# A change to a kernel

A Trainium2 kernel in Tile. Each change is traced through the code before it is run; then its result is given, and at the end why.

## The inputs

From the reference program:

~~~python
D_MODEL = 1024
BATCH = 1
SEQ = 256
DEPTH = 1
CHUNK = 64
CONV_DIM = D_MODEL
CONV_WIDTH = 31
GLA_HEADS = 4
GLA_DK = D_MODEL // 2
GLA_DV = D_MODEL
GLA_HK = GLA_DK // GLA_HEADS
GLA_HV = GLA_DV // GLA_HEADS
GATE_RANK = 16
GATE_TAU = 16.0
N_GROUPS = 8
EXPERTS_PER_GROUP = 8
N_EXPERTS = N_GROUPS * EXPERTS_PER_GROUP
TOP_K = 2
D_EXPERT = D_MODEL // 2
MOE_BLOCK = 128
LN_EPS = 1e-5
RMS_EPS = 1e-6
DEEPNORM_ALPHA = (2.0 * DEPTH) ** 0.25
DEEPNORM_BETA = (8.0 * DEPTH) ** -0.25
IN_SPLITS = (CONV_DIM, CONV_DIM, GLA_DK, GLA_DK, GLA_DV, GLA_DV, GATE_RANK, D_MODEL, D_MODEL)
D_IN_PROJ = sum(IN_SPLITS)
PLE_DIM = 256
EPS = 1e-6
LRU_WIDTH = 1024
LRU_BLOCKS = 8
LRU_BLOCK = LRU_WIDTH // LRU_BLOCKS
LRU_CONV = 4
LRU_C = 8.0
N_HEADS = 8
HEAD_DIM = 128
N_KV_HEADS = 2
GROUP = N_HEADS // N_KV_HEADS
ATTN_WIDTH = N_HEADS * HEAD_DIM
KV_WIDTH = N_KV_HEADS * HEAD_DIM
IDX_HEADS = 8
IDX_DIM = 64
TOPK_MAX = 256
Q_BLOCK = 128
N_BUCKETS = 32
MAX_DISTANCE = 128
D_FF = 3072
def setup_inputs(seed=0):
    out = dict(first_inputs(seed))
    for name, value in second_inputs(seed + 1).items():
        if name != "x":
            out[name + "_2"] = value
    return out
def setup_inputs(seed=0):
    import zlib
    import numpy as np
    out = dict(_drawn_inputs(seed))
    spreads = {}
    factors = {'b_in': 3.885,
     'conv_b': 3.681,
     'conv_ln_g': 2.86,
     'conv_ln_b': 5.34,
     'b_conv_out': 4.132,
     'b_gate_up': 3.554,
     'gla_norm_g': 3.708,
     'b_router_group': 6.873,
     'b_router_expert': 7.423,
     'lru_conv_b_2': 4.165,
     'lru_ba_2': 64.0,
     'lru_bx_2': 43.147,
     'q_norm_2': 8.0,
     'k_norm_2': 8.0,
     'ffn_conv_b_2': 8.0,
     'ple_norm_2': 7.568}
    for name, (base, spread) in spreads.items():
        noise = np.random.default_rng([zlib.crc32(name.encode()), seed]).standard_normal(out[name].shape)
        drawn = base * np.exp(spread * noise) if base else spread * noise
        out[name] = __import__('jax').numpy.asarray(drawn.astype(out[name].dtype))
    for name, factor in factors.items():
        out[name] = (out[name] * factor).astype(out[name].dtype)
    return out
~~~

## The kernel

This version passes the check below. Parts that the changes do not touch are left out, as marked.

~~~python
import math
from contextlib import ExitStack
import numpy as np
import concourse.bass as bass
import concourse.tile as tile
from concourse import mybir
F32 = mybir.dt.float32
F32R = mybir.dt.float32r
I32 = mybir.dt.int32
U32 = mybir.dt.uint32
AF = mybir.ActivationFunctionType
ALU = mybir.AluOpType
AX = mybir.AxisListType
PSUM = bass.MemoryType.PSUM
T = 256
D = 1024
P = 128
KC = D // P
NT = T // P
# ... lines 20 to 23 left out
N_EXP = 64
CAP = 32
# ... lines 26 to 52 left out
NVEC = _pack(VEC, [
# ... lines 54 to 56 left out
    ("q_norm", 1), ("k_norm", 1), ("fconv_w", 72), ("fconv_b", 24), ("ln1_b", 8), ("ln1_g", 8), ("mix_norm", 8),
])
NROW = _pack(ROW, [
    ("b_k", 512), ("b_v", 1024), ("b_out", 1024),
    ("ln1_g", 1024), ("ln1_b", 1024), ("ln2_g", 1024), ("ln2_b", 1024),
    ("ffn_norm", 1024), ("ple_norm", 1024), ("b_rt", 72),
])
NCON = _pack(CON, [("ident", 128), ("sl", 128), ("su", 128), ("cind", 2), ("iota", 64), ("causal", 128), ("buck", 384)])
# ... lines 65 to 69 left out
def consts():
# ... lines 71 to 75 left out
    put("ident", np.eye(P))
# ... lines 77 to 88 left out
def layout(inp):
# ... lines 90 to 92 left out
    out["x"] = np.ascontiguousarray(x.reshape(NT, P, D).transpose(1, 0, 2)).reshape(P, NT * D)
# ... lines 94 to 114 left out
    wm = np.empty((N_EXP, 6, P, 2, 1024), np.float32)
    wm[:, 0:4, :, :, 0:512] = g["w1"][0].reshape(N_EXP, 4, 2, P, 512).transpose(0, 1, 3, 2, 4)
    wm[:, 0:4, :, :, 512:1024] = g["w3"][0].reshape(N_EXP, 4, 2, P, 512).transpose(0, 1, 3, 2, 4)
    wm[:, 4:6] = g["w2"][0].reshape(N_EXP, 4, P, 2, 512).transpose(0, 3, 2, 1, 4).reshape(N_EXP, 2, P, 2, 1024)
    out["wm"] = wm.reshape(N_EXP, 6, P, 2048)
    w2 = g["w_in_2"][0]
    lx, lg, qq, kk, vv, qi, ki, wi, ga, gb = np.split(w2, np.cumsum([1024, 1024, 1024, 256, 256, 512, 64, 8, 1024])[:9], axis=1)
# ... lines 122 to 128 left out
    out["w2"] = np.concatenate(parts, 0)
    w = np.concatenate([ki, wi], 1)
    out["wsm2"] = np.ascontiguousarray(w.reshape(KC, P, -1).transpose(1, 0, 2)).reshape(P, -1)
    wab = np.concatenate([g["lru_wa_2"][0], g["lru_wx_2"][0]], 0)
    out["wab"] = np.ascontiguousarray(wab.transpose(1, 0, 2)).reshape(P, 16 * P)
    pT = g["p_2"][0, 0].T.reshape(2, P, T).transpose(1, 0, 2).reshape(P, 2 * T)
    wp = g["w_ple_proj_2"][0].reshape(2, P, 2, 512).transpose(2, 1, 0, 3).reshape(2, P, D)
    out["wpp"] = np.ascontiguousarray(np.concatenate([wp, np.stack([pT, pT])], 2))
    out["rel"] = np.ascontiguousarray(g["rel_bias_2"])
    vec = {
# ... lines 139 to 144 left out
        "fconv_w": g["ffn_conv_w_2"][0], "fconv_b": g["ffn_conv_b_2"][0], "ln1_b": g["ln1_b"][0], "ln1_g": g["ln1_g"][0], "mix_norm": g["mix_norm_2"][0],
    }
    out["vec"] = np.ascontiguousarray(np.concatenate([_pcol(vec[n]) for n in VEC], 1))
    row = {
# ... lines 149 to 151 left out
        "ffn_norm": g["ffn_norm_2"][0], "ple_norm": g["ple_norm_2"][0],
# ... lines 153 to 157 left out
class Part:
    def __init__(self, ts, i):
        self.ts, self.i = ts, i
    def __getitem__(self, at):
        p, k, t = at
# ... lines 163 to 169 left out
class Builder:
    def __init__(self, tc, I, ctx):
        self.tc, self.nc, self.I = tc, tc.nc, I
# ... lines 173 to 175 left out
        self.after, self.ready, self.held = None, [], []
# ... lines 177 to 180 left out
        self.ring = pool(name="ring", bufs=N_RING[0])
        self.small = pool(name="small", bufs=2)
        self.psum = pool(name="psum", bufs=8, space=PSUM)
# ... lines 184 to 187 left out
        self.x1 = self.cpool.tile([P, NT, D], F32, tag="x1", name="x1")
        self.pa, self.pb = pool(name="pa", bufs=1), pool(name="pb", bufs=1)
        self.gain = self.cpool.tile([P, D], F32, tag="gain", name="gain")
# ... lines 191 to 193 left out
    def t(self, pool, shape, tag, dt=F32, bufs=None):
        kw = {} if bufs is None else {"bufs": bufs}
        return pool.tile(shape, dt, tag=tag, name=self.nm(tag), **kw)
# ... lines 197 to 201 left out
    def c(self, name):
        o, n = CON[name]
        return self.con[:, o:o + n]
    def row(self, pool, name, tag=None, n=None, bufs=None):
        o, w = ROW[name]
        t = self.t(pool, [P, w], tag or name, bufs=bufs)
        self.nc.sync.dma_start(t, self.I["row"][0:1, o:o + w].to_broadcast([P, w]))
        return t
    def spread_row(self, t, name):
        nc = self.nc
        o, w = ROW[name]
        nc.scalar.dma_start(t[0:1, :], self.I["row"][0:1, o:o + w])
        def part(c):
            ps = self.ps()
# ... lines 216 to 223 stand in the diff
        self.nc.sync.dma_start(w, src)
        return w
    def next_w(self):
        self.wi += 1
        if self.ready:
            return self.ready.pop(0)
        return self.load(self.W[self.wi - 1])
    def pump(self, n=None):
        if n is None:
# ... lines 233 to 239 left out
    def split(self, src, shape, pool, tag="hl"):
        nc = self.nc
        hi = self.t(pool, shape, tag + "h", F32R, bufs=3)
        lo = self.t(pool, shape, tag + "l", F32R, bufs=2)
        n = 2 if self.wi == 1 else 1
        lo_after, self.lo_after = self.lo_after, None
        def late(i):
            r = self.after[i] if self.after is not None else lo_after if i else None
            return self.tc.issue_after(r.ins) if r is not None else ExitStack()
        for i in range(n):
            ks = slice(i * shape[1] // n, (i + 1) * shape[1] // n)
            with late(0):
                nc.scalar.copy(hi[:, ks], src[:, ks])
            with late(1):
                nc.vector.tensor_tensor(lo[:, ks], src[:, ks], hi[:, ks].bitcast(F32), ALU.subtract)
        self.pump(self.npump)
        return hi, lo
    def weights(self, k):
        v = lambda a: a.rearrange("p (k c) -> p k c", k=k)
        if self.held:
            hi, lo = self.held.pop(0)
# ... lines 261 to 271 stand in the diff
    def proj_T(self, n, xh, xl, evac, j0=0):
        nc = self.nc
        for j in range(j0, j0 + n):
            whole = self.wi in self.whole
            fresh = bool(self.held)
            if not whole:
                hi, lo = self.weights(8)
            ps = self.ps().rearrange("p (m t) -> p m t", m=2)
            if whole:
                w = self.next_w().rearrange("p (k c) -> p k c", k=8)
# ... lines 282 to 289 left out
            for m in range(2):
                o = ps[:, m, :]
                ms = slice(m * P, (m + 1) * P)
                hh = [(hi, xh, k) for k in range(8)]
                hl = [(hi, xl, k) for k in range(8)]
                lh = [(lo, xh, k) for k in range(8)]
                seq = hh + lh + hl if fresh else [p for q in zip(hh, hl) for p in q] + lh
                for i, (w, y, k) in enumerate(seq):
# ... lines 298 to 301 left out
    def proj_cat(self, j, xh, xl, evac):
        nc = self.nc
        if self.held:
            return self.proj_T(1, xh, xl, evac, j)
        hi, lo = self.weights(8)
        e = self.t(self.cat, [P, 2, T], "e")
        for m in range(2):
            ps = self.ps()
            ms = slice(m * P, (m + 1) * P)
            for k in range(8):
                nc.tensor.matmul(ps, hi[:, k, ms], xh.both(k), start=(k == 0), stop=(k == 7), skip_group_check=True)
            o = ps[:, :T]
            for k in range(8):
                nc.tensor.matmul(o, lo[:, k, ms], xh[:, k, :], start=False, stop=(k == 7), skip_group_check=True)
            if m == 0:
                self.pump(self.npump)
            nc.scalar.copy(e[:, m, :], ps[:, T:])
            nc.vector.tensor_tensor(e[:, m, :], o, e[:, m, :], ALU.add)
        evac(j, e)
    def proj_tok(self, nk, xh, xl, evac, ahead=False):
        nc = self.nc
        pss = [self.ps() for _ in range(NT)]
        for kg in range(nk):
            hi, lo = self.weights(4)
            for t in range(NT):
                ts = slice(t * P, (t + 1) * P)
                for i in range(4):
                    k = 4 * kg + i
                    nc.tensor.matmul(pss[t], xh[:, k, ts], hi[:, i, :], start=(k == 0), stop=False)
                    nc.tensor.matmul(pss[t], xl[:, k, ts], hi[:, i, :], start=False, stop=False)
                for i in range(4):
                    k = 4 * kg + i
                    nc.tensor.matmul(pss[t], xh[:, k, ts], lo[:, i, :], start=False, stop=(k == 4 * nk - 1))
                if t == 0:
                    self.pump(self.npump)
                    if ahead and kg == nk - 1:
                        self.split_ahead()
        for t in range(NT):
            evac(t, pss[t])
# ... lines 341 to 347 left out
    def norm_gain(self, st, t, y, out, g):
# ... lines 349 to 353 left out
        for c in range(2):
            cs = slice(c * 512, (c + 1) * 512)
            r = nc.vector.scalar_tensor_tensor(out[:, cs], y[c], mv[:, 0:1], g[:, cs], ALU.subtract, ALU.mult)
        return rs, r
    def norm_end(self, out, rs, b):
        for c in range(2):
            cs = slice(c * 512, (c + 1) * 512)
            self.nc.vector.scalar_tensor_tensor(out[:, cs], out[:, cs], rs, b[:, cs], ALU.mult, ALU.add)
    def setup(self):
        nc, I = self.nc, self.I
# ... lines 364 to 366 left out
        self.xt = self.t(self.ring, [P, KC, T], "w")
        w = self.t(self.ring, [P, 2048], "w")
        for h in range(2):
            hs = slice(4 * h, 4 * h + 4)
            nc.sync.dma_start(self.xt[:, hs, :], I["xT"].rearrange("p (k t) -> p k t", k=KC)[:, hs, :])
            nc.sync.dma_start(w[:, h * 1024:(h + 1) * 1024], I["w1"][0][:, h * 1024:(h + 1) * 1024])
        self.ready += [w, self.load(I["w1"][1])]
        self.wsm = self.t(cp, [P, KC, 88], "wsm")
        self.rel = self.t(cp, [32, 8], "rel")
        nc.sync.dma_start(self.wsm, I["wsm"].rearrange("p (k c) -> p k c", k=KC))
        nc.sync.dma_start(self.vec, I["vec"])
        nc.sync.dma_start(self.con, I["con"])
        nc.sync.dma_start(self.rel, I["rel"])
        o, n = ROW["b_rt"]
        self.b_rt = self.t(cp, [P, n], "b_rt")
        nc.sync.dma_start(self.b_rt[0:1, :], I["row"][0:1, o:o + n])
    def block1(self):
        nc, I, tc = self.nc, self.I, self.tc
        self.W, self.wi = I["w1"], 0
        ident = self.c("ident")
        with ExitStack() as es:
            self.hl = es.enter_context(tc.tile_pool(name="hl1", bufs=3, side="right"))
            late = es.enter_context(tc.tile_pool(name="late", bufs=2, side="right"))
            front = es.enter_context(ExitStack())
            self.moe_ctx = ExitStack()
            s = self.s1 = self.moe_ctx.enter_context(tc.tile_pool(name="s1", bufs=5))
            self.g8 = self.moe_ctx.enter_context(tc.tile_pool(name="g8", bufs=4))
# ... lines 394 to 397 left out
            def q4(shape):
                if not rest:
                    w = self.t(self.g8, [P, 2, 1024], "w")
# ... lines 401 to 405 left out
            xh, xl = s8([P, KC, T], F32R), s8([P, KC, T], F32R)
            for h in range(2):
                hs = slice(4 * h, 4 * h + 4)
                nc.scalar.copy(xh[:, hs, :], xtv[:, hs, :])
                nc.vector.tensor_tensor(xl[:, hs, :], xtv[:, hs, :], xh[:, hs, :].bitcast(F32), ALU.subtract)
            gup = self.t(g4, [P, 513], "gup")
            nc.sync.dma_start(gup, I["gup"])
# ... lines 413 to 430 left out
            def dec1():
                for t in range(NT):
                    ps = self.ps()
                    lps.append(ps)
# ... lines 435 to 437 left out
            def dec2():
                nc.scalar.activation(ed, ed, AF.Ln, bias=1.0)
                for t in range(NT):
                    nc.vector.scalar_tensor_tensor(la[:, t, :], lps[t], 0.0, ed[:, t, :], ALU.min, ALU.subtract)
# ... lines 442 to 455 left out
            acc = self.t(self.pa, [P, 8, T], "w")
# ... lines 457 to 465 left out
            pa = {}
            def ev_g(j, o):
                sg = e2([P, 2, T])
                for i in range(2):
                    m = 2 * j + i
                    nc.scalar.activation(sg[:, i, :], o[:, i, :], AF.Sigmoid, bias=self.v("b_g", m))
                    nc.vector.scalar_tensor_tensor(u[:, m, :], pa[j][:, i, :], self.v("b_a", m), sg[:, i, :], ALU.add, ALU.mult)
                self.bg += [lambda m=m, k=k: tap(m, k) for k in reversed(range(CW)) for m in (2 * j, 2 * j + 1)]
            for i in range(4):
                self.proj_T(1, xh, xl, pa.__setitem__, i)
                self.proj_T(1, xh, xl, ev_g, i)
# ... lines 477 to 481 left out
            self.proj_tok(2, xh, xl, ev_k)
# ... lines 483 to 487 left out
            self.proj_T(2, xh, xl, ev_q)
# ... lines 489 to 494 left out
            self.proj_T(4, xh, xl, ev_r)
            vt = self.x1
            bv = self.row(self.pb, "b_v", "w")
            for c in range(2):
                cs = slice(c * 512, (c + 1) * 512)
                self.proj_tok(2, xh, xl, lambda t, o: nc.vector.tensor_tensor(vt[:, t, cs], o, bv[:, cs], ALU.add))
            oh, ol = self.t(late, [P, 8, T], "m", F32R), self.t(late, [P, 8, T], "m", F32R)
            states, pso, rso = [], {}, {}
            def state(t, hp):
                if hp == 0:
                    states.extend([q4([P, 4, 256]) for _ in range(2)])
                pss = [self.ps() for _ in range(2)]
                for i in range(2):
                    h = 2 * hp + i
                    for b in range(2):
                        r = b * 64
                        nc.tensor.matmul(pss[b][:, i * 256:(i + 1) * 256], kt[r:r + 64, t, h * P:(h + 1) * P],
                                         vt[r:r + 64, t, h * 256:(h + 1) * 256], start=True, stop=True, tile_position=(r, 0))
                for b in range(2):
                    n = 2 * t + b
                    st, ps = states[n], pss[b]
                    if n == 0:
                        nc.scalar.copy(st[:, 2 * hp:2 * hp + 2, :], ps.rearrange("p (i v) -> p i v", i=2))
# ... lines 518 to 538 left out
            def outT(t, hp):
# ... lines 540 to 544 left out
                for i in range(4):
                    nc.tensor.transpose(ps[:, i * P:(i + 1) * P], og[:, i * P:(i + 1) * P], ident)
# ... lines 547 to 553 left out
            def gate(b0):
# ... lines 555 to 559 left out
                self.proj_T(4, xh, xl, ev)
                return sg
            self.early = [self.load(I["wm"][0, 0], s), self.load(I["wm"][0, 1], self.pb)]
# ... lines 563 to 575 left out
            self.early += [self.load(I["wm"][0, 2 + j], p) for j, p in enumerate((s, s, self.g8))]
            mh, ml = self.t(late, [P, 8, T], "m", F32R), self.t(late, [P, 8, T], "m", F32R)
            def ev_c(j, o):
# ... lines 579 to 585 left out
                nc.scalar.copy(mh[:, js, :], sv)
                nc.vector.tensor_tensor(ml[:, js, :], sv, mh[:, js, :].bitcast(F32), ALU.subtract)
            self.proj_T(4, zh, zl, ev_c)
            self.early.append(self.load(I["wm"][0, 5], self.pa))
# ... lines 590 to 592 left out
            nc.sync.dma_start(x1, I["x"].rearrange("p (t d) -> p t d", t=NT))
            self.load_gain("b_out")
            for t in range(NT):
                nc.vector.scalar_tensor_tensor(x1[:, t, :], x1[:, t, :], ALPHA, self.gain, ALU.mult, ALU.add)
            self.load_gain("ln1_b")
            nc.scalar.mul(self.gain, self.gain, ALPHA)
# ... lines 599 to 604 left out
            def rbias0():
# ... lines 606 to 609 left out
                nc.scalar.copy(self.b_rt[0:1, :], ps[0:1, :72])
            def rbias1():
                ps = self.ps()
                nc.tensor.matmul(ps[:, :72], self.ones[0:1, :], self.b_rt[0:1, :], start=True, stop=True)
                nc.scalar.copy(self.b_rt, ps[:, :72])
# ... lines 615 to 617 left out
            def rcenter():
# ... lines 619 to 622 left out
                nc.vector.scalar_tensor_tensor(wr, ps[:, :72].rearrange("p (o n) -> p o n", o=1).to_broadcast([P, KC, 72]), -1.0 / D, wr,
                                               ALU.mult, ALU.add)
            pl = []
            def xT(c, t):
                ps = self.ps()
                ts = slice(t * P, (t + 1) * P)
                for i in range(4):
                    f = 4 * c + i
                    nc.tensor.transpose(ps[:, i * P:(i + 1) * P], x1[:, t, f * P:(f + 1) * P], ident)
                nc.scalar.copy(x1T[:, 4 * c:4 * c + 4, ts], ps.rearrange("p (i t) -> p i t", i=4))
            def logits(c, t):
                if c == 0:
                    pl.append(self.ps())
# ... lines 636 to 653 left out
            with tc.issue_after(r.ins):
                for t in range(NT):
                    for c in range(2):
                        nc.tensor.matmul(self.acc[t][c], ident, self.gain[:, c * 512:(c + 1) * 512], start=True, stop=True)
# ... lines 658 to 660 left out
    def conv_norm(self, acc, s8, q4, g4, zs):
# ... lines 662 to 676 left out
        def n1b():
            ps = self.ps()
            nc.tensor.matmul(ps[:, :T], self.ones, red[0], start=True, stop=True)
            nc.scalar.mul(mean, ps[:, :T], 1.0 / D)
            pv.extend([self.ps(), self.ps()])
        def n2(h):
            hs = slice(4 * h, 4 * h + 4)
            nc.vector.tensor_tensor(acc[:, hs, :], acc[:, hs, :], bc(mean), ALU.subtract)
# ... lines 685 to 687 left out
        def n3():
# ... lines 689 to 691 left out
            for t in range(NT):
                rs = self.t(self.small, [P, 1], "crs")
                self.rpow(rs, pv[t][:, 0:1], 1.0 / D, LN_EPS)
                nc.vector.tensor_scalar(diag[:, t, :], self.c("ident"), rs, None, ALU.mult)
        def n3b():
            ps = self.ps()
            nc.tensor.matmul(ps[:, :T], self.ones, diag.rearrange("p t c -> p (t c)"), start=True, stop=True)
            rstd.append(ps[:, :T])
            zs.extend([s8([P, 8, T], F32R), s8([P, 8, T], F32R)])
        def n4(h):
# ... lines 702 to 706 left out
            nc.scalar.copy(zh[:, hs, :], acc[:, hs, :])
            nc.vector.tensor_tensor(zl[:, hs, :], acc[:, hs, :], zh[:, hs, :].bitcast(F32), ALU.subtract)
        n1()
        self.fg += [n1b, lambda: n2(0), lambda: n2(1), n3, n3b, lambda: n4(0), lambda: n4(1)]
    def route(self, q, sel, ind):
        nc = self.nc
        ident = self.c("ident")
        nc.scalar.copy(sel[:, 0, :], self.c("su"))
        nc.scalar.copy(sel[:, 1, :], self.ones)
        room = [0]
        def sm(shape):
# ... lines 718 to 720 left out
            for i, d in enumerate(shape[:1:-1]):
# ... lines 722 to 730 left out
        last = lambda a: a.rearrange("p (t o) -> p t o", o=1).to_broadcast(B8)
# ... lines 732 to 735 left out
        nc.vector.tensor_tensor(oh, gl, last(gm), ALU.is_equal)
        nc.vector.scalar_tensor_tensor(oh, oh, -100.0, io8, ALU.mult, ALU.add)
        nc.vector.tensor_reduce(im, oh, AX.X, ALU.min)
        nc.vector.tensor_tensor(oh, oh, last(im), ALU.is_equal)
# ... lines 740 to 757 left out
        ps = self.ps()
# ... lines 759 to 766 left out
        def weights():
            v1, v2 = v8[:, :, 0:1].rearrange("p t o -> p (t o)"), v8[:, :, 1:2].rearrange("p t o -> p (t o)")
            nc.vector.tensor_tensor(d, v2, v1, ALU.subtract)
            nc.vector.tensor_tensor(ex, gl, last(gm), ALU.subtract)
            nc.scalar.activation(d, d, AF.Exp)
            nc.scalar.activation(ex, ex, AF.Exp)
            nc.vector.tensor_tensor(e1, el, last(v1), ALU.is_equal)
            nc.vector.tensor_scalar(od, d, 1.0, -1.0, ALU.subtract, ALU.mult)
            nc.vector.tensor_tensor(e1, e1, last(od), ALU.mult)
            nc.vector.tensor_tensor(e1, e1, last(d), ALU.add)
# ... lines 777 to 780 left out
            nc.vector.tensor_tensor(e1, e1, last(w1), ALU.mult)
# ... lines 782 to 786 left out
    def residual(self, ln):
        nc = self.nc
        g, y = ln[:, 0:D], ln[:, D:2 * D]
        def part(t):
            nc.vector.scalar_tensor_tensor(y, self.x1[:, t, :], ALPHA, g, ALU.mult, ALU.mult)
            for c in range(2):
                nc.tensor.matmul(self.acc[t][c], self.c("ident"), y[:, c * 512:(c + 1) * 512], start=False, stop=True,
                                 skip_group_check=True)
        return [lambda t=t: part(t) for t in range(NT)]
    def gather(self, G, xg, ne, e0=0):
        nc = self.nc
        cs, n = slice(e0 * CAP, ne * CAP), (ne - e0) * CAP
        def part(k):
            ps = self.ps()
            for t in range(NT):
                nc.tensor.matmul(ps[:, :n], self.x1[:, t, k * P:(k + 1) * P], G[:, t, cs], start=(t == 0), stop=(t == NT - 1))
            if k % 2:
                nc.scalar.activation(xg[:, k, cs], ps[:, :n], AF.Identity, bias=self.v("ln1_b", k), scale=self.v("ln1_g", k))
            else:
                nc.vector.tensor_scalar(xg[:, k, cs], ps[:, :n], self.v("ln1_g", k), self.v("ln1_b", k), ALU.mult, ALU.add)
        return [lambda k=k: part(k) for k in range(KC)]
    def expert(self, wts, xg, c0, ys, r0, q, fill=None, rest=None, pre=()):
        nc = self.nc
        fill = list(fill or [])
        def more(r):
            if fill:
                with self.tc.issue_after(r.ins):
# ... lines 814 to 817 left out
        pa = self.ps()
        for k in range(KC):
            for f in pre[k + 2:k + 3]:
                f()
            w = wts[k // 2][:, (k % 2) * 1024:(k % 2 + 1) * 1024]
            for j in range(4):
                r = nc.tensor.matmul(pa[j * 32:(j + 1) * 32, :256], xg[:, k, c0:c0 + CAP], w[:, j * 256:(j + 1) * 256],
# ... lines 825 to 828 left out
        nc.scalar.activation(h, pa[0:64, :256], AF.Silu)
        nc.vector.tensor_tensor(h, h, pa[64:128, :256], ALU.mult)
        pt = self.ps()
        for i in range(2):
            nc.tensor.transpose(pt[:, i * 64:(i + 1) * 64], h[:, i * P:(i + 1) * P], self.c("ident")[0:64, 0:64])
        hT = self.t(q, [P, 2, 2, CAP], "hT")
        nc.vector.tensor_copy(hT, pt[:, 0:128].rearrange("p (i a c) -> p i a c", i=2, a=2))
        for c in range(2):
            py = [self.ps() for _ in range(2)]
            for k in range(4):
                w = wts[4 + c][:, k * 512:(k + 1) * 512]
# ... lines 840 to 842 left out
            for j in range(4):
                eng = nc.scalar.copy if j % 2 else nc.vector.tensor_copy
# ... lines 845 to 848 left out
    def combine(self, WT, ys, rows=P):
        def part(c, t):
            self.nc.tensor.matmul(self.acc[t][c], WT[:rows, t * P:(t + 1) * P], ys[:rows, c * 512:(c + 1) * 512],
                                  start=False, stop=True, skip_group_check=True)
        return [lambda c=c, t=t: part(c, t) for c in range(2) for t in range(NT)]
    def moe(self):
        nc, tc = self.nc, self.tc
        wm = self.I["wm"]
        with ExitStack() as es:
# ... lines 858 to 865 left out
            weights = self.route(self.t(s, [P, D], "ys"), sel, self.t(s, [P, T], "WT", F32R)[:, 0:P].rearrange("p (t e) -> p t e", t=NT))
            rk, wt = self.rk, self.wt
            iota = self.c("iota")
            turn = [self.s1, self.pb, self.s1, self.s1, self.g8, self.pa] + [self.ring2] * N_RING[1] + [self.g8] * 3 \
                + [self.s1] + [self.ring] * N_RING[0] + [ring3] * N_RING[2] + [self.s1]
            self.nl = 6
            n3, first = [0], {i: self.t(ring3, [P, 2048], f"w{i}", bufs=1) for i in range(N_RING[2])}
            def load(src):
                if self.early:
                    return self.early.pop(0)
                pool = turn[self.nl % len(turn)]
                self.nl += 1
                if pool is self.pa and e >= 59:
                    pool = ring3
                if pool is ring3:
                    i = RING3[n3[0] % N_RING[2]]
                    n3[0] += 1
                    w = first.pop(i) if i in first else self.t(ring3, [P, 2048], f"w{i}", bufs=1)
                    nc.sync.dma_start(w, src)
                    return w
                return load(src) if pool is self.pb and self.rb is not None else self.load(src, pool)
            self.rb = None
            for g in range(16):
# ... lines 889 to 901 left out
                if g < 15:
                    WT, ys = self.t(s, [P, T], "WT"), self.t(s, [P, D], "ys")
                else:
                    w = self.t(self.s1, [P, 2048], "w")
                    WT, ys = w[:, D:D + T], w[:, 0:D]
                def slot_weights():
# ... lines 908 to 910 left out
                    for t in range(NT):
                        nc.tensor.transpose(ps[ns, t * P:(t + 1) * P], W[:, t, ns], self.c("ident"))
                    nc.scalar.copy(WT[ns], ps[ns, :T])
# ... lines 914 to 917 left out
                for i in range(ne):
                    e = 4 * g + i
                    if e < Z_MIN:
                        wts = [load(wm[e, j]) for j in range(6)]
                    else:
                        x = bass.ds(nc.sync.value_load(order[0:1, e:e + 1], min_val=Z_MIN, max_val=N_EXP - 1), 1)
                        wts = [load(wm[x, j].rearrange("o p c -> (o p) c")) for j in range(6)]
                    if e == 59:
                        lgb = self.t(self.pa, [P, 2048], "w")
                        lg, lb = lgb[:, 0:D], lgb[:, D:]
# ... lines 928 to 935 left out
                    r = self.expert(wts, xg, i * CAP, ys, i * CAP, q, fill, rest, pre if e == 0 else ())
# ... lines 937 to 942 left out
                    if e == 9:
                        ln1 = self.t(self.s1, [P, 2048], "w")
                        ln1_row = self.spread_row(ln1[:, 0:D], "ln1_g")
# ... lines 946 to 949 left out
                        self.rb = self.t(self.pb, [P, 8, T], "w")
                    j = N_BIAS * (e - E_BIAS)
                    if 0 <= j < T:
                        self.early_bias(j, min(N_BIAS, T - j), self.rel)
                late = WT, ys
                if g != 14:
                    with tc.issue_after(r.ins):
                        for f in comb[1:] if g == 15 else self.combine(WT, ys):
                            f()
            st = self.t(self.small, [P, NT, 2, 6], "bst", bufs=1)
# ... lines 960 to 973 stand in the diff
        iota = self.c("iota")
        w, v = w.rearrange("p t c -> p (t c)"), v.rearrange("p t c -> p (t c)")
        sh, ns, tmp = w[:, 0:64], w[:, 64:128], w[:, 128:256].rearrange("p (t e) -> p t e", t=NT)
        isz, key, order, z, sel = v[:, 0:64], v[:, 64:128], v[:, 128:192], v[:, 192:193], v[:, 194:196]
        nc.vector.tensor_scalar(key, cnt, 0.5, None, ALU.is_lt)
        nc.vector.scalar_tensor_tensor(key, iota, Z_MIN - 0.5, key, ALU.is_gt, ALU.mult)
        nc.vector.scalar_tensor_tensor(key, key, -100.0, iota, ALU.mult, ALU.add)
        nc.vector.tensor_reduce(z, key, AX.X, ALU.min)
        nc.vector.tensor_scalar(z, z, 100.0, N_EXP - 1.0, ALU.add, ALU.min)
        nc.vector.tensor_scalar(sh, iota, z, None, ALU.is_ge)
# ... lines 984 to 1003 left out
    def moe_rest_tables(self, cnt, s):
# ... lines 1005 to 1016 left out
        nc.vector.tensor_tensor(st, en, nb, ALU.subtract)
# ... lines 1018 to 1022 left out
    def moe_rest(self, tabs, rk, wt, s, q, lst):
# ... lines 1024 to 1027 left out
        with tc.If(total > 0):
            with tc.For_i(0, total, 1):
# ... lines 1030 to 1040 left out
                nc.vector.tensor_scalar(a, st, jc, -1.0, ALU.subtract, ALU.mult)
                nc.vector.scalar_tensor_tensor(a, a, 1.0, S, ALU.add, ALU.mult)
                nc.vector.tensor_reduce(ef[:, 1:2], a, AX.X, ALU.add)
                nc.vector.tensor_scalar(ef[:, 1:2], ef[:, 1:2], S[:, 63:64], float(CAP), ALU.subtract, ALU.mult)
                G = self.t(s, [P, NT, CAP], "rG", bufs=1)
                Wr = self.t(s, [P, NT, CAP], "rW", bufs=1)
                rw = self.t(s, [P, NT, 2], "rrw", bufs=1)
                for t in range(NT):
                    for i, src in enumerate((rk, wt)):
                        nc.vector.tensor_tensor(a, S, src[:, t, :], ALU.mult)
                        nc.vector.tensor_reduce(rw[:, t, i:i + 1], a, AX.X, ALU.add)
                    nc.vector.tensor_tensor(rw[:, t, 0:1], rw[:, t, 0:1], ef[:, 1:2], ALU.subtract)
                    nc.vector.tensor_scalar(G[:, t, :], iota[:, 1:CAP + 1], rw[:, t, 0:1], None, ALU.is_equal)
# ... lines 1054 to 1060 stand in the diff
                xg = tail[:, D + T:D + 2 * T].rearrange("p (k c) -> p k c", k=KC)
                for f in self.gather(G, xg, 1):
                    f()
                ps = self.ps()
                for t in range(NT):
                    nc.tensor.transpose(ps[0:CAP, t * P:(t + 1) * P], Wr[:, t, :], self.c("ident"))
                nc.vector.tensor_copy(WT[0:CAP, :], ps[0:CAP, :T])
                self.expert(wts, xg, 0, ys, 0, q)
                for f in self.combine(WT, ys, CAP):
                    f()
# ... lines 1071 to 1076 left out
        ps = self.ps()
        for i in range(n):
            j = j0 + i
            x = 127 - j if j < 128 else 127 + 128 - (j - 128)
            nc.tensor.matmul(ps[:, i * 8:(i + 1) * 8], self.con[0:32, o + x:o + x + P], rel, start=True, stop=True)
        nc.vector.tensor_copy(self.rb[:, :, j0:j0 + n], ps[:, :n * 8].rearrange("p (j h) -> p h j", h=8))
    def sq_half(self, ss, t, c):
        return self.nc.scalar.activation(self.ps(), self.x1[:, t, c * 512:(c + 1) * 512], AF.Square, scale=D ** -0.5, accum_out=ss[:, t, c:c + 1])
    def rms_scale(self, ss, t):
        nc = self.nc
        m, rs = self.t(self.small, [P, 1], "rms"), self.t(self.small, [P, 1], "rrs")
        nc.vector.tensor_scalar(m, ss[:, t, 0:1], ss[:, t, 1:2], RMS_EPS, ALU.add, ALU.add)
        nc.gpsimd.tensor_tensor(rs, m, self.mhalf[:, :1], ALU.pow)
# ... lines 1090 to 1096 stand in the diff
        rs = self.rms_scale(ss, t)
        xs = self.t(q, [P, D], "q", bufs=self.nq)
        for b in range(2):
            bs = slice(b * 512, (b + 1) * 512)
            nc.vector.scalar_tensor_tensor(xs[:, bs], self.x1[:, t, bs], rs, self.gain[:, bs], ALU.mult, ALU.mult)
            ps = self.ps()
            for i in range(4):
                f = 4 * b + i
                nc.tensor.transpose(ps[:, i * P:(i + 1) * P], xs[:, f * P:(f + 1) * P], self.c("ident"))
            ks, ts = slice(4 * b, 4 * b + 4), slice(t * P, (t + 1) * P)
            r = self.split_psum(hi[:, ks, ts], lo[:, ks, ts], ps.rearrange("p (i t) -> p i t", i=4))
        return r[1]
    def rms_cols(self, dgs, hi, lo, name):
        nc = self.nc
        pss = [self.ps().rearrange("p (i t) -> p i t", i=2) for _ in range(4)]
        for t in range(NT):
            for k in range(KC):
                nc.tensor.matmul(pss[k // 2][:, k % 2, t * P:(t + 1) * P], self.x1[:, t, k * P:(k + 1) * P], dgs[t], start=True, stop=True)
        for k in range(KC):
            ps, g = pss[k // 2][:, k % 2, :], self.v(name, k)
            r = (nc.scalar.activation(hi[:, k, :], ps, AF.Copy, scale=g),
                 nc.vector.scalar_tensor_tensor(lo[:, k, :], ps, g, hi[:, k, :].bitcast(F32), ALU.mult, ALU.subtract))
        return r
# ... lines 1120 to 1136 left out
    def ple(self, c):
        nc = self.nc
        w = self.t(self.ring, [P, 2048], "w")
        nc.sync.dma_start(w[:, 0:1536], self.I["wpp"][c])
        def part(t):
            ps = self.ps()
            for k in range(2):
                nc.tensor.matmul(ps, w[:, D + k * T + t * P:D + k * T + (t + 1) * P], w[:, k * 512:(k + 1) * 512],
                                 start=(k == 0), stop=(k == 1))
            return ps
        return part
    def block2(self, out, dgs):
        nc, I, tc = self.nc, self.I, self.tc
        self.W, self.wi, self.whole = I["w2"], 0, ()
        x = self.x1
        ident = self.c("ident")
        def q4(shape, dt=F32):
            return self.t(qp, shape, "q", dt)
        with ExitStack() as es:
            self.hl = es.enter_context(tc.tile_pool(name="hl2", bufs=3))
            s = es.enter_context(tc.tile_pool(name="s2", bufs=6))
            inner = es.enter_context(ExitStack())
            qp = inner.enter_context(tc.tile_pool(name="q2", bufs=7))
            self.nq = 7
            def s8(shape, dt=F32):
                return self.t(s, shape, "s", dt)
            c8 = self.t(self.small, [P, 8], "c8", bufs=1)
            self.softplus_neg(c8, self.v("lam", 0, 8))
# ... lines 1165 to 1174 stand in the diff
            yh, yl = s8([P, 8, T], F32R), s8([P, 8, T], F32R)
            cw = VEC["lconv_w"][0]
            lr = []
            def gates(m):
                self.after = None
                ua, r, ii = lr[m // 4]
                i = m % 4
                ps = self.ps()
                nc.tensor.matmul(ps[:, 0:T], wab[:, m, :], ua[:, i, :], start=True, stop=True)
                nc.tensor.matmul(ps[:, T:2 * T], wab[:, 8 + m, :], ua[:, i, :], start=True, stop=True)
# ... lines 1185 to 1204 left out
            for g in range(2):
                ua = q4([P, 4, T])
                lr.append((ua, q4([P, 4, T]), q4([P, 4, T])))
# ... lines 1208 to 1218 left out
                self.proj_T(2, xh, xl, ev_x, 2 * g)
# ... lines 1220 to 1224 left out
            kv = self.t(at, [P, NT, 512], "kv")
            self.proj_tok(2, xh, xl, lambda t, o: nc.scalar.copy(kv[:, t, :], o))
            vv = kv[:, :, 256:512]
            kT = self.t(at, [P, 2, T], "kT")
            gk = self.t(self.small, [P, 1], "gk")
            nc.vector.tensor_tensor(gk, self.v("q_norm"), self.v("k_norm"), ALU.mult)
            def knorm():
                for t in range(NT):
                    ss = self.t(self.small, [P, 2], "kss")
                    rs = self.t(self.small, [P, 2], "krs")
                    for h in range(2):
                        e = self.t(at, [P, T], "rl", bufs=2)[:, :P]
                        nc.scalar.activation(e, kv[:, t, h * P:(h + 1) * P], AF.Square, accum_out=ss[:, h:h + 1])
                    self.rpow(rs, ss, 1.0 / P, RMS_EPS)
                    for h in range(2):
                        nc.vector.tensor_scalar(kv[:, t, h * P:(h + 1) * P], kv[:, t, h * P:(h + 1) * P], rs[:, h:h + 1], None, ALU.mult)
            def ktrans():
                psk = self.ps()
                for t in range(NT):
                    for h in range(2):
                        nc.tensor.transpose(psk[:, h * T + t * P:h * T + (t + 1) * P], kv[:, t, h * P:(h + 1) * P], ident)
                nc.scalar.mul(kT, psk.rearrange("p (h t) -> p h t", h=2), gk)
            bg(knorm)
            qT = self.t(self.pa, [P, 8, T], "w")
            pss = [self.ps() for _ in range(NT)]
            def ev_q(j, o):
                nc.vector.tensor_copy(qT[:, 2 * j:2 * j + 2, :], o)
                e = self.t(at, [P, 2, T], "qs", bufs=2)
                nc.scalar.activation(e, o, AF.Square)
                def sums():
                    for m in range(2):
                        for t in range(NT):
                            nc.tensor.matmul(pss[t][:, 2 * j + m:2 * j + m + 1], e[:, m, t * P:(t + 1) * P], self.ones[:, 0:1], start=True, stop=True)
                self.fg += [nop, sums]
            self.proj_T(4, xh, xl, ev_q)
            rq = self.t(at, [P, NT, 8], "rq")
            def qnorm():
                for t in range(NT):
                    self.rpow(rq[:, t, :], pss[t][:, 0:8], 1.0 / P, RMS_EPS)
                nc.vector.tensor_scalar(rq, rq, 128.0 ** -0.5, None, ALU.mult)
            self.fg.append(qnorm)
            qiT = q4([P, 4, T])
            self.proj_T(2, xh, xl, lambda j, o: nc.scalar.copy(qiT[:, 2 * j:2 * j + 2, :], o))
            wsm2 = self.t(self.ring, [P, KC, 72], "w")
            nc.sync.dma_start(wsm2, I["wsm2"].rearrange("p (k c) -> p k c", k=KC))
            wsh, wsl = self.split(wsm2, [P, KC, 72], self.hl)
            kiT = self.t(at, [P, T], "kiT")
            ps = self.ps()
            for k in range(KC):
                nc.tensor.matmul(ps[0:72, :T], wsh[:, k, :], xh[:, k, :], start=(k == 0), stop=False)
                nc.tensor.matmul(ps[0:72, :T], wsh[:, k, :], xl[:, k, :], start=False, stop=False)
                nc.tensor.matmul(ps[0:72, :T], wsl[:, k, :], xh[:, k, :], start=False, stop=(k == KC - 1))
            wiT = self.t(at, [P, 2, T], "qs", bufs=2)[:, 0, :]
            nc.scalar.copy(wiT[64:72, :], ps[64:72, :T])
            for r in (0, 64):
                nc.scalar.copy(kiT[r:r + 64, :], ps[0:64, :T])
            wis = self.t(at, [P, NT, 8], "wis")
            def wiswap():
                ps = self.ps()
                for t in range(NT):
                    nc.tensor.transpose(ps[:, t * 8:(t + 1) * 8], wiT[64:72, t * P:(t + 1) * P], ident[64:72, 64:72])
                nc.vector.tensor_scalar(wis, ps[:, :16].rearrange("p (t h) -> p t h", t=NT), 8.0 ** -0.5, None, ALU.mult)
            cz = self.c("causal")
            nm = self.t(at, [P, P], "nm")
            nc.vector.tensor_scalar(nm, cz, 1.0, 3.0e38, ALU.subtract, ALU.mult)
            neg = [self.t(at, [P, T], "sc%d" % t) for t in range(NT)]
            pair = []
            def score(t, h):
# ... lines 1293 to 1300 left out
                e = self.t(at, [P, T], "rl", bufs=2)
# ... lines 1302 to 1310 left out
            def top8(t, i):
# ... lines 1312 to 1315 left out
                if i == 7:
# ... lines 1317 to 1319 left out
                    nc.vector.tensor_scalar(sc[:, :n], sc[:, :n], 1.0, 1.0e30, ALU.subtract, ALU.mult)
# ... lines 1321 to 1325 left out
            def soft(t, h):
# ... lines 1327 to 1329 left out
                L = self.t(at, [P, T], "L", bufs=5)
# ... lines 1331 to 1343 left out
            def probT(t, h):
                L = Ls.pop((t, h))
                pt = self.ps()
                for b in range(t + 1):
                    nc.tensor.transpose(pt[:, b * P:(b + 1) * P], L[:, b * P:(b + 1) * P], ident)
                if t == 0:
                    nc.scalar.copy(PT0[:, h, :], pt[:, :P])
                else:
                    nc.scalar.copy(PT1[:, :, h, :], pt[:, :2 * P].rearrange("p (b t) -> p b t", b=2))
# ... lines 1353 to 1367 left out
            def ev_l(j, o):
                i = slice(2 * (j % 2), 2 * (j % 2) + 2)
                js = slice(2 * j, 2 * j + 2)
                gl = self.t(at, [P, 2, T], "qs", bufs=2)
                nc.scalar.activation(gl, o, AF.Gelu_apprx_tanh)
                nc.vector.tensor_tensor(gl, gl, lr[j // 2][0][:, i, :], ALU.mult)
                nc.scalar.copy(yh[:, js, :], gl)
                nc.vector.tensor_tensor(yl[:, js, :], gl, yh[:, js, :].bitcast(F32), ALU.subtract)
            self.proj_T(4, xh, xl, ev_l)
            self.npump = 2
            m1 = s8([P, 8, T])
            for g in range(2):
                sg = q4([P, 4, T])
                self.proj_T(2, xh, xl, lambda j, o: nc.scalar.activation(
# ... lines 1382 to 1385 left out
            self.proj_T(4, xh, xl, lambda j, o: nc.scalar.activation(
# ... lines 1387 to 1401 left out
            def ev_b(j, o):
                m = slice(2 * j, 2 * j + 2)
                sv = sgb[j // 2][:, 2 * (j % 2):2 * (j % 2) + 2, :]
                nc.vector.scalar_tensor_tensor(sv, sv, 1.0, o, ALU.add, ALU.mult)
                nc.vector.tensor_tensor(m1[:, m, :], m1[:, m, :], sv, ALU.add)
                nc.scalar.copy(mh[:, m, :], m1[:, m, :])
                nc.vector.tensor_tensor(ml[:, m, :], m1[:, m, :], mh[:, m, :].bitcast(F32), ALU.subtract)
            self.proj_T(4, oh, ol, ev_b)
            def ev_o(c, t, o, f):
                cs = slice(c * 512, (c + 1) * 512)
                xc = x[:, t, cs]
# ... lines 1413 to 1433 stand in the diff
            self.nq = 4
            self.cat = es.enter_context(tc.tile_pool(name="cat", bufs=3))
            fw = VEC["fconv_w"][0]
            hh, hl = [], []
            for i in range(12):
                gt = q4([P, 2, T])
                if i % 4 == 0:
                    pl, tg = (s, "s") if i < 8 else (sf, "sf")
                    hh.append(self.t(pl, [P, 8, T], tg, F32R))
                    hl.append(self.t(pl, [P, 8, T], tg, F32R))
# ... lines 1444 to 1455 left out
                def ev_fu(j, o):
# ... lines 1457 to 1459 left out
                    nc.scalar.copy(h, gt)
                    nc.vector.tensor_tensor(l, gt, h.bitcast(F32), ALU.subtract)
                self.proj_cat(i, xh, xl, ev_fg)
                self.proj_cat(i, xh, xl, ev_fu)
            class Cat:
                def __init__(self, ts):
                    self.ts = ts
                def __getitem__(self, i):
                    return self.ts[i[1] // 8][:, i[1] % 8, i[2]]
            ss = self.t(self.small, [P, NT, 2], "rss")
            for c in range(2):
                self.proj_tok(6, Cat(hh), Cat(hl), lambda t, o: ev_o(c, t, o, 1.0), ahead=c == 1)
            xh, xl = ple_norm(1)
            for c in range(2):
                cs = slice(c * 512, (c + 1) * 512)
# ... lines 1475 to 1481 stand in the diff
def kernel(**inputs):
    import concourse.bacc as bacc
    from concourse.bass_utils import run_bass_kernel_spmd
    nc = bacc.Bacc("TRN2", target_bir_lowering=False, num_devices=1)
    lay = layout(inputs)
    arrays, I = {}, {}
    for name, a in lay.items():
        arrays[f"in_{name}_dram"] = a
        I[name] = nc.dram_tensor(f"in_{name}_dram", a.shape, mybir.dt.from_np(a.dtype), kind="ExternalInput").ap()
    out = nc.dram_tensor("out_0_dram", (1, T, D), F32, kind="ExternalOutput").ap()
    with tile.TileContext(nc) as tc, ExitStack() as ctx:
        b = Builder(tc, I, ctx)
        b.setup()
        b.block1()
        ss = b.moe()
        b.block2(out[0], ss)
    r = run_bass_kernel_spmd(nc, [arrays], core_ids=[0])
    return r.results[0]["out_0_dram"]
~~~

## The check

Each version is built for the chip and then run in the instruction-level simulator with its race detector on. The run must end, and the outputs must be finite and agree with the reference within bounds. A version can fail by a data race, a semaphore race, a deadlock, NaN or inf, wrong values, a read of memory that it has not written, or a refusal by the build. The simulator fills memory that was never written with NaN and refuses most reads of bytes that still belong to an earlier tile. Tile gives a tile its slot at its first write; tiles of one tag take their slots in the order in which the code first writes them, while other ready work may be reordered; a deadlock over slots is found when the kernel is built.

## Change 1, to the kernel above

~~~diff
--- before.py
+++ after.py
@@ -216,8 +216,10 @@
             nc.tensor.matmul(ps, self.ones[0:1, :], t[0:1, c:c + 512], start=True, stop=True)
             nc.scalar.copy(t[:, c:c + 512], ps)
         return [lambda c=c: part(c) for c in range(0, w, 512)]
-    def load_gain(self, name):
+    def load_gain(self, name, place=None):
         o, w = ROW[name]
+        if place is not None:
+            self.gain = place
         self.nc.sync.dma_start(self.gain, self.I["row"][0:1, o:o + w].to_broadcast([P, w]))
     def load(self, src, pool=None):
         w = self.t(pool or self.ring, [P, 2048], "w")
@@ -261,11 +263,12 @@
             self.pump(self.npump)
             return v(hi), v(lo)
         return self.split(v(self.next_w()), [P, k, 2048 // k], self.hl)
-    def split_ahead(self):
+    def split_ahead(self, after=None):
         w = self.next_w()
         hi, lo = self.t(self.hl, [P, 2048], "hlh", F32R, bufs=3), self.t(self.hl, [P, 2048], "hll", F32R, bufs=2)
         self.nc.scalar.copy(hi, w)
-        self.nc.vector.tensor_tensor(lo, w, hi.bitcast(F32), ALU.subtract)
+        with self.tc.issue_after(after.ins) if after is not None else ExitStack():
+            self.nc.vector.tensor_tensor(lo, w, hi.bitcast(F32), ALU.subtract)
         self.held.append((hi, lo))
     def split_psum(self, hi, lo, ps):
         return self.nc.scalar.copy(hi, ps), self.nc.vector.tensor_tensor(lo, ps, hi.bitcast(F32), ALU.subtract)
@@ -960,14 +963,20 @@
             for c in range(2):
                 for t in range(NT):
                     self.ln_stats(st, t, c, self.acc[t][c])
+            part = self.ple(0)
+            self.wab = self.load(self.I["wab"])
+            self.ready += [self.load(self.I["w2"][j]) for j in range(2)]
+            pss = [part(0)]
             self.moe_rest(tabs, rk, wt, s, q, st)
+            pss.append(part(1))
+            self.pp0 = self.gain.rearrange("p (t c) -> p t c", t=NT)
             ss, dgs = self.t(self.small, [P, NT, 2], "rss"), []
             for t in range(NT):
+                nc.scalar.copy(self.pp0[:, t, :], pss[t])
                 self.norm_end(self.x1[:, t, :], self.norm_gain(st, t, self.acc[t], self.x1[:, t, :], lg)[0], lb)
                 for c in range(2):
                     last = self.sq_half(ss, t, c)
                 dgs.append(self.rms_diag(ss, t))
-            self.after = last, None
             return dgs
     def leave_out(self, cnt, rk, wt, w, v):
         nc = self.nc
@@ -1054,7 +1063,7 @@
                     nc.vector.tensor_scalar(Wr[:, t, :], G[:, t, :], rw[:, t, 1:2], None, ALU.mult)
                 nc.vector.tensor_scalar(jc, jc, 1.0, None, ALU.add)
                 e = nc.sync.value_load(ei[0:1, 0:1], min_val=0, max_val=N_EXP - 1)
-                wts = [self.load(self.I["wm"][bass.ds(e, 1), j].rearrange("o p c -> (o p) c"), self.s1 if j < 2 else self.ring)
+                wts = [self.load(self.I["wm"][bass.ds(e, 1), j].rearrange("o p c -> (o p) c"), self.s1 if j < 2 else self.g8)
                        for j in range(6)]
                 tail = self.t(self.s1, [P, 2048], "w")
                 ys, WT = tail[:, 0:D], tail[:, D:D + T]
@@ -1090,7 +1099,7 @@
         return rs
     def rms_diag(self, ss, t):
         dg = self.c("buck")[:, t * P:(t + 1) * P]
-        self.nc.vector.tensor_scalar(dg, self.c("ident"), self.rms_scale(ss, t), None, ALU.mult)
+        self.dg_end = self.nc.vector.tensor_scalar(dg, self.c("ident"), self.rms_scale(ss, t), None, ALU.mult)
         return dg
     def rms_T(self, ss, q, hi, lo, t):
         nc = self.nc
@@ -1165,10 +1174,10 @@
             nc8 = self.t(self.small, [P, 8], "nc8", bufs=1)
             nc.vector.tensor_scalar(nc8, c8, -8.0, None, ALU.mult)
             nc.vector.tensor_scalar(c8, c8, 8.0, None, ALU.mult)
-            wab = self.load(I["wab"]).rearrange("p (n d) -> p n d", n=16)
+            wab = self.wab.rearrange("p (n d) -> p n d", n=16)
+            self.split_ahead(self.dg_end)
             xh, xl = s8([P, KC, T], F32R), s8([P, KC, T], F32R)
-            self.after = self.after[0], self.rms_cols(dgs, xh, xl, "mix_norm")[1]
-            self.load_gain("ffn_norm")
+            self.after = self.rms_cols(dgs, xh, xl, "mix_norm")
             at = inner.enter_context(tc.tile_pool(name="at", bufs=1))
             bg = self.bg.append
             self.npump = 1
@@ -1413,21 +1422,24 @@
                 nc.vector.scalar_tensor_tensor(xc, o, f, xc, ALU.mult, ALU.add)
                 self.sq_half(ss, t, c)
             ss = self.t(self.small, [P, NT, 2], "rss")
+            self.load_gain("ffn_norm", self.t(at, [P, NT, 512], "kv").rearrange("p t c -> p (t c)"))
             for c in range(2):
                 self.proj_tok(2, mh, ml, lambda t, o: ev_o(c, t, o, 0.5), ahead=c == 1)
-            pp = self.t(self.pa, [P, NT, D], "w")
+            ppb = self.t(self.pa, [P, 2 * D], "w")
+            pp = [self.pp0, ppb[:, 0:D].rearrange("p (t c) -> p t c", t=NT)]
             def ple_norm(c):
                 ts = [s8([P, 4, 2, T], F32R) for _ in range(2)]
                 hi, lo = Part(ts, 0), Part(ts, 1)
-                part, pss = self.ple(c), []
+                part, pss = self.ple(1) if c else None, []
                 for t in range(NT):
-                    pss.append(part(t))
+                    if c:
+                        pss.append(part(t))
                     self.lo_after = self.rms_T(ss, qp, hi, lo, t)
-                for t in range(NT):
-                    nc.scalar.copy(pp[:, t, c * 512:(c + 1) * 512], pss[t])
+                for t, ps in enumerate(pss):
+                    nc.scalar.copy(pp[1][:, t, :], ps)
                 return hi, lo
             xh, xl = ple_norm(0)
-            self.load_gain("ple_norm")
+            self.load_gain("ple_norm", ppb[:, D:])
             inner.close()
             qp = es.enter_context(tc.tile_pool(name="q3", bufs=4))
             sf = es.enter_context(tc.tile_pool(name="sf", bufs=2))
@@ -1475,7 +1487,7 @@
                 def ev_p(t, o):
                     e = self.t(qp, [P, 512], "q", bufs=4)
                     nc.scalar.activation(e, o, AF.Sigmoid)
-                    nc.vector.tensor_tensor(e, e, pp[:, t, cs], ALU.mult)
+                    nc.vector.tensor_tensor(e, e, pp[c][:, t, :], ALU.mult)
                     nc.vector.tensor_tensor(e, e, x[:, t, cs], ALU.add)
                     nc.sync.dma_start(out[t * P:(t + 1) * P, cs], e)
                 self.proj_tok(2, xh, xl, ev_p)
~~~

### Trace

1. The hunks in order.
- `load_gain` gains `place`, which rebinds `self.gain`.
- `split_ahead` gains `after`, an issue edge on the `lo` subtract.
- The end of `moe` now loads `wpp[0]`, `wab` and two `w2` pieces (tag "w", ring). It runs PLE matmuls into two PSUM tiles, one on each side of `moe_rest`, and copies them into the old gain tile. `self.after` is no longer set there.
- `moe_rest` takes pieces 2 to 5 from `g8` instead of `ring`.
- `rms_diag` keeps `self.dg_end`.
- `block2` takes `self.wab`, splits `w2[0]` ahead, and sets `self.after` to the `rms_cols` pair.
- The ffn gain goes into a second "kv" tile. `ppb` in `pa` holds PLE half 1 and the ple gain.
- `ev_p` reads `pp[c][:, t, :]`.

2. Ring slots. New live ring tiles: wpp, wab, w2[0], w2[1], so four. wpp lives until `part(1)`, which follows `moe_rest`. Could a loop tile take the wpp slot, or could the loop wait on it for ever? The loop's weights now come from `self.s1 if j < 2 else self.g8`, and the printed loop body has no other ring tile. The four tiles therefore stay put if `N_RING[0]` is at least 4. That constant is on a left-out line. The removed code loaded pieces j=2..5 into the same ring, four per trip, which fits such a depth without proving it. With three slots, the w2[1] load would wait for a reader placed after the loop. The printed lines do not settle this, so it stays a risk.

3. `g8` slots: `bufs=4`, tag "w" in [P, 2, 1024] or [P, 2048], 8 KiB either way. One trip needs pieces 2, 3, 4, 5, so four slots. Is one still held? `turn` contains `self.g8` once plus three times, so the expert stream cycles through the pool, and each weight tile is last read in its expert. The next trip reuses a slot after the earlier expert's matmuls, an order Tile tracks. `s1` needs two weights and `tail`, three of five, as before. `moe_rest` runs at the indentation of the `moe` body, where `self.s1` is still used, and both pools share `moe_ctx`. This closes on the printed lines.

4. PSUM. Eight banks; `self.acc[t][c]` takes four. `pss[0]` holds a fifth across the loop, leaving three. In a trip: `gather` takes one `ps` at a time for k=0, 1, ..., 7, each evacuated. The `Wr` transposes use one. `expert` uses `pa`, released by the two ops that make `h`, then `pt`, then two `py` per half. The most needed by its own dependencies is `pt` with `py` or two `py`, at most three, and a further request waits for an evacuation that depends on no later bank. After the loop `pss[1]` makes six, and `sq_half` cycles the remaining two. `pss[0]` is one matmul group in its own bank (`start=(k == 0), stop=(k == 1)`), so no other group's start clears its bits. No deadlock and no shared bank.

5. Crossing the loop. `part(0)` writes before `tc.If`, and `nc.scalar.copy(self.pp0[:, t, :], pss[t])` reads after it. The loads for wab and w2 may still be in flight at loop entry. Could a loop semaphore reset disturb their completion? Semaphores are generated by Tile, whose default back edge drains and barriers the engines. No manual increment was added. The exact treatment of a DMA started before the loop is not printed, so no fault can be claimed.

6. Gain tile as `pp0`. `self.gain.rearrange("p (t c) -> p t c", t=NT)` turns 1024 columns into [P, 2, 512]; `pss[t]` is [P, 512]. Does a later `load_gain` overwrite it? Both calls in `block2` pass `place`, which rebinds `self.gain` before the DMA, and the removed `load_gain("ffn_norm")` was the one that wrote the old tile. Its earlier reader in `block1`, the identity matmul from `self.gain`, is ordered by tile tracking. `norm_gain` uses `lg` and `norm_end` uses `lb`, both from `lgb`, not the gain. The ScalarE copy reads PSUM and writes fp32 SBUF, which is legal.

7. Weight stream. `self.W, self.wi = I["w2"], 0` comes first in `block2`, and `self.ready` holds w2[0], w2[1]. `split_ahead` calls `next_w`: wi=1, pops w2[0]. `self.hl` is already the new "hl2" pool. The first `proj_T` trip finds `fresh` true, and `weights(8)` pops `held`. The next takes wi=2 and pops w2[1]; later ones are loaded by `next_w` itself once `ready` is empty, and `setup` prefills `ready` with two pieces in the same way. Does a leftover in `ready` shift the order? `moe` uses its own `load` and `early`; nothing printed there appends to `ready` earlier. The `wi == 1` double split is skipped, which only changes the number of instructions.

8. Issue edges. `dg_end` is a VectorE `tensor_scalar` traced in `moe`, outside the loop; the gated subtract is VectorE and later, so the edge points backward. `self.after = self.rms_cols(...)` is (ScalarE, VectorE); in `split`, `late(0)` gates the ScalarE copy and `late(1)` the VectorE subtract, matching engines. `rms_cols` needs neither `held` nor a later split, so no cycle. `self.after[0]` is no longer read from `moe`.

9. "kv" reuse. The second tile [P, NT, 512] has the first's shape and tag, `bufs=1`. Are `vv` readers traced before it? `proj_T(4, oh, ol, ev_b)` precedes the call and consumes attention output, so all reads of `vv` feeding it are earlier in the trace. The flattened AP is [P, 1024], matching the row DMA. `rms_T` in `ple_norm(0)` reads it before `inner.close()`; afterwards `self.gain` is `ppb[:, D:]`, so no stale name crosses the close.

10. `ppb` is [P, 2048] in `pa`, like `qT`. First write is the ple gain DMA into columns 1024 to 2047; `ple_norm(1)` writes columns 0 to 1023 through `pp[1]` for t=0, 1. `ple_norm(0)` has `pss` empty, so its copy loop does nothing. `ev_p`: c=0 reads `pp0`, filled in `moe`; c=1 reads `pp[1]`. Every byte read has a writer, and the wpp halves 0 and 1 match c.

11. Weighing. No certain fault appears. The riskiest new access is `part(1)` reading wpp after the loop; the move of `moe_rest` weights to `self.g8` closes reuse of its slot. The remaining exposure is the unseen ring depth (deadlock) and DMAs pending at loop entry. The forecast is a pass.

Verdict before the run: it passes the check (chance of passing: 77 in 100).

### Result

The version passed the check. It also gave the right result on a Trainium2 chip.

## Why change 1 passed

A near version deadlocked:

~~~text
DeadlockException: Deadlock detected!
Tile ps_1454_10599 (needed by I-10531, BassTileConditionalBlock from kernel.py::1039) is waiting for a slot of tag 'ps' of pool 'psum' (bufs=8); only 5 of that tag's slots are held (by ps_1439_10514, ps_271_2639, ps_272_2640, ps_273_2641, ps_274_2642), but this control-flow block can't start until as many are free as its body uses.
Tile w_1514_10995 (needed by I-10996, InstDMACopy from kernel.py::226) is waiting for a slot of tag 'w' of pool 'ring' (bufs=4); all of that tag's slots are held by w_1435_10506, w_1436_10508, w_1437_10510, w_1438_10512.
[cut]
~~~

From that version to this one:

~~~diff
--- before.py
+++ after.py
@@ -973,11 +973,9 @@
             ss, dgs = self.t(self.small, [P, NT, 2], "rss"), []
             for t in range(NT):
+                nc.scalar.copy(self.pp0[:, t, :], pss[t])
                 self.norm_end(self.x1[:, t, :], self.norm_gain(st, t, self.acc[t], self.x1[:, t, :], lg)[0], lb)
                 for c in range(2):
                     last = self.sq_half(ss, t, c)
                 dgs.append(self.rms_diag(ss, t))
-            with tc.issue_after(last.ins):
-                for t in range(NT):
-                    nc.scalar.copy(self.pp0[:, t, :], pss[t])
             return dgs
     def leave_out(self, cnt, rk, wt, w, v):
~~~

The rule comes from the message: a "control-flow block can't start until as many are free as its body uses". Before `tc.If(total > 0)`, `self.acc` holds four of the eight PSUM slots and `part(0)` a fifth. Tiles of one tag are first written in code order, so `part(0)` cannot move behind the block's own `ps` tiles. Its slot must therefore be released first.

`nc.scalar.copy(self.pp0[:, t, :], pss[t])` allows that. It stands after `moe_rest`, but at t=0 needs only `pss[0]` and the old gain tile, so Tile may schedule it ahead of the block, leaving four slots free.

The near version put both copies under `tc.issue_after(last.ins)`. `last` is a `sq_half` that reads `x1` normalised from `acc`, into which the block's `combine` accumulates. The copy then had to follow the block, and the block needed the copy's slot. The message shows this: five held, `ps_1439_10514` (likely `pss[0]`) and four that are likely `acc`. Three free did not suffice.

The ring line is likely a consequence: the four holders match wpp, `wab` and two `w2` pieces, and wpp is freed only by `part(1)`, after the block. The early issue of the copy is inferred; no schedule is printed.

The trace in hindsight. Step 4 decided it, by a wrong account. "`pss[0]` holds a fifth across the loop, leaving three" and "at most three" are false as the condition: with five held the near version's block could not start. Three free are too few, and the pass with `acc` still held implies that four suffice. "After the loop `pss[1]` makes six" is likewise five, since `pss[0]` is released earlier. "No deadlock" held only because the copy carries no edge to `last`, which step 4 never examined.

Step 2 rested on a left-out line; the message settles it with "(bufs=4)", exactly the four tiles counted. Step 5 left loads pending at loop entry open; the simulator and chip runs met no fault there. Step 6 calls `load_gain("ffn_norm")` the one call that wrote the old gain tile; the former `load_gain("ple_norm")` wrote it too, but it now passes `place`, so the step's conclusion stands. Step 11 named wpp as the riskiest access, not the PSUM slot.

To carry over. When a PSUM tile is written before a Tile control-flow block and its evacuation is traced after it, count the slots the whole block needs free at entry, and check whether any issue edge pins that evacuation behind the block.
